# Residual halves of every third FFN weight unit built by a ScalarE negation and an accumulating GpSimd DMA instead of a VectorE subtract

A Trainium2 kernel in raw Bass, reviewed for correctness before it was run.

## The reference

~~~python
import math
import jax, jax.numpy as jnp
from jax import lax
import numpy as np
D_MODEL = 1024
BATCH = 1
SEQ = 256
DEPTH = 2
N_MIXERS = 2
MIX_WIDTH = 2 * D_MODEL
EPS = 1e-6
MEM_LEN = 256
MEM_HEADS = 4
MEM_WIDTH = MIX_WIDTH // 4
MEM_HEAD_DIM = MEM_WIDTH // MEM_HEADS
SSD_HEAD_DIM = 64
SSD_INNER = MIX_WIDTH - MEM_WIDTH
SSD_HEADS = SSD_INNER // SSD_HEAD_DIM
SSD_GROUPS = 4
SSD_HEADS_PER_GROUP = SSD_HEADS // SSD_GROUPS
SSD_STATE = 128
SSD_CONV = 4
SSD_CHUNK = 128
SSD_CONV_DIM = SSD_INNER + 2 * SSD_GROUPS * SSD_STATE
SSD_IN = SSD_INNER + SSD_CONV_DIM + SSD_HEADS + MEM_WIDTH
SB_HEAD_DIM = 128
SB_WIDTH = MIX_WIDTH - MEM_WIDTH
SB_HEADS = SB_WIDTH // SB_HEAD_DIM
SB_BLOCK = 128
SB_IN = 3 * SB_WIDTH + MEM_WIDTH
FFN_HIDDEN = ((-(-8 * D_MODEL // 3) + 255) // 256) * 256
N_SSD_LAYERS = (DEPTH + 1) // 2
N_SB_LAYERS = DEPTH // 2
kernel_name = "hybrid_ssd_stickbreak_memxattn_trunk"
def _rmsnorm(x, g):
    xf = x.astype(jnp.float32)
    y = xf * lax.rsqrt(jnp.mean(xf * xf, axis=-1, keepdims=True) + EPS)
    return (y * g.astype(jnp.float32)).astype(x.dtype)
def _swiglu(h, w_gate_up, w_down):
    g, u = jnp.split(h @ w_gate_up, 2, axis=-1)
    return (jax.nn.silu(g) * u) @ w_down
def _memory_attention(q, mem_n, w_kv, q_g, k_g):
    b, s = q.shape[:2]
    m = mem_n.shape[1]
    q = _rmsnorm(q.reshape(b, s, MEM_HEADS, MEM_HEAD_DIM), q_g)
    k, v = jnp.split(mem_n @ w_kv, 2, axis=-1)
    k = _rmsnorm(k.reshape(b, m, MEM_HEADS, MEM_HEAD_DIM), k_g)
    v = v.reshape(b, m, MEM_HEADS, MEM_HEAD_DIM)
    scores = jnp.einsum("bshd,bmhd->bhsm", q, k).astype(jnp.float32) * (MEM_HEAD_DIM ** -0.5)
    p = jax.nn.softmax(scores, axis=-1).astype(v.dtype)
    o = jnp.einsum("bhsm,bmhd->bshd", p, v)
    return o.reshape(b, s, MEM_WIDTH)
def _causal_depthwise_conv(u, w, bias):
    c = u.shape[-1]
    out = lax.conv_general_dilated(
        u, w[:, None, :].astype(u.dtype), window_strides=(1,),
        padding=[(SSD_CONV - 1, 0)], dimension_numbers=("NWC", "WIO", "NWC"),
        feature_group_count=c)
    return out + bias
def _ssd_chunked(xs, dt, a, bm, cm):
    b, s = xs.shape[:2]
    nc = s // SSD_CHUNK
    L, G, R, P, N = SSD_CHUNK, SSD_GROUPS, SSD_HEADS_PER_GROUP, SSD_HEAD_DIM, SSD_STATE
    f32 = jnp.float32
    xdt = (xs.astype(f32) * dt[..., None]).reshape(b, nc, L, G, R, P)
    da = (dt * a).reshape(b, nc, L, G, R)
    bm = bm.astype(f32).reshape(b, nc, L, G, N)
    cm = cm.astype(f32).reshape(b, nc, L, G, N)
    cs = jnp.cumsum(da, axis=2)
    causal = jnp.tril(jnp.ones((L, L), dtype=bool))[:, :, None, None]
    seg = jnp.where(causal, cs[:, :, :, None] - cs[:, :, None, :], -jnp.inf)
    w_intra = jnp.einsum("bclgn,bcsgn->bclsg", cm, bm)[..., None] * jnp.exp(seg)
    y_diag = jnp.einsum("bclsgr,bcsgrp->bclgrp", w_intra, xdt)
    decay_to_end = jnp.exp(cs[:, :, -1:] - cs)
    chunk_states = jnp.einsum("bclgn,bclgr,bclgrp->bcgrpn", bm, decay_to_end, xdt)
    chunk_decay = jnp.exp(cs[:, :, -1])
    def step(state, inp):
        st, dec = inp
        return state * dec[..., None, None] + st, state
    h0 = jnp.zeros((b, G, R, P, N), f32)
    _, h_in = lax.scan(step, h0, (jnp.moveaxis(chunk_states, 1, 0), jnp.moveaxis(chunk_decay, 1, 0)))
    h_in = jnp.moveaxis(h_in, 0, 1)
    y_off = jnp.einsum("bclgn,bcgrpn->bclgrp", cm, h_in) * jnp.exp(cs)[..., None]
    return (y_diag + y_off).reshape(b, s, SSD_HEADS, P)
def _ssd_mix(h, mem_n, w_in, conv_w, conv_b, dt_bias, a_log, d_skip, norm_g, w_out,
             mem_w_kv, mq_g, mk_g):
    b, s, _ = h.shape
    proj = h @ w_in
    z, xbc, dt_raw, q_mem = jnp.split(
        proj, [SSD_INNER, SSD_INNER + SSD_CONV_DIM, SSD_INNER + SSD_CONV_DIM + SSD_HEADS], axis=-1)
    xbc = jax.nn.silu(_causal_depthwise_conv(xbc, conv_w, conv_b))
    xs, bm, cm = jnp.split(xbc, [SSD_INNER, SSD_INNER + SSD_GROUPS * SSD_STATE], axis=-1)
    dt = jax.nn.softplus(dt_raw.astype(jnp.float32) + dt_bias.astype(jnp.float32))
    a = -jnp.exp(a_log.astype(jnp.float32))
    xs = xs.reshape(b, s, SSD_HEADS, SSD_HEAD_DIM)
    y = _ssd_chunked(xs, dt, a,
                     bm.reshape(b, s, SSD_GROUPS, SSD_STATE),
                     cm.reshape(b, s, SSD_GROUPS, SSD_STATE))
    y = y + d_skip.astype(jnp.float32)[:, None] * xs.astype(jnp.float32)
    y = y.reshape(b, s, SSD_INNER) * jax.nn.silu(z.astype(jnp.float32))
    gs = SSD_INNER // SSD_GROUPS
    y = _rmsnorm(y.reshape(b, s, SSD_GROUPS, gs), norm_g.reshape(SSD_GROUPS, gs))
    y = y.reshape(b, s, SSD_INNER).astype(h.dtype)
    o_mem = _memory_attention(q_mem, mem_n, mem_w_kv, mq_g, mk_g)
    return jnp.concatenate([y, o_mem], axis=-1) @ w_out
def _stick_breaking(q, k, v):
    seq = q.shape[1]
    scale = SB_HEAD_DIM ** -0.5
    outs = []
    for blk in range(seq // SB_BLOCK):
        t0 = blk * SB_BLOCK
        end = t0 + SB_BLOCK
        qb, kb, vb = q[:, t0:end], k[:, :end], v[:, :end]
        z = jnp.einsum("bthd,bshd->bhts", qb, kb).astype(jnp.float32) * scale
        causal = jnp.arange(end)[None, :] < jnp.arange(t0, end)[:, None]
        log_1m = jnp.where(causal, jax.nn.log_sigmoid(-z), 0.0)
        log_survive = lax.cumsum(log_1m, axis=3, reverse=True) - log_1m
        w = jnp.where(causal, jnp.exp(jax.nn.log_sigmoid(z) + log_survive), 0.0)
        outs.append(jnp.einsum("bhts,bshd->bthd", w.astype(vb.dtype), vb))
    return jnp.concatenate(outs, axis=1)
def _sb_mix(h, mem_n, w_in, q_g, k_g, w_out, mem_w_kv, mq_g, mk_g):
    b, s, _ = h.shape
    q, k, v, q_mem = jnp.split(h @ w_in, [SB_WIDTH, 2 * SB_WIDTH, 3 * SB_WIDTH], axis=-1)
    shp = (b, s, SB_HEADS, SB_HEAD_DIM)
    q = _rmsnorm(q.reshape(shp), q_g)
    k = _rmsnorm(k.reshape(shp), k_g)
    o = _stick_breaking(q, k, v.reshape(shp)).reshape(b, s, SB_WIDTH)
    o_mem = _memory_attention(q_mem, mem_n, mem_w_kv, mq_g, mk_g)
    return jnp.concatenate([o, o_mem], axis=-1) @ w_out
def setup_inputs(seed: int = 0) -> dict:
    key = jax.random.key(seed)
    ks = jax.random.split(key, 24)
    nrm = jax.random.normal
    res_scale = 1.0 / math.sqrt(2 * DEPTH)
    dt = jnp.exp(jax.random.uniform(ks[10], (N_SSD_LAYERS, SSD_HEADS))
                 * (math.log(0.1) - math.log(0.001)) + math.log(0.001))
    return {
        "x": nrm(ks[0], (BATCH, SEQ, D_MODEL), jnp.float32),
        "mem": nrm(ks[1], (BATCH, MEM_LEN, D_MODEL), jnp.float32),
        "mix_norm_g": 1.0 + 0.02 * nrm(ks[2], (DEPTH, D_MODEL)),
        "ffn_norm_g": 1.0 + 0.02 * nrm(ks[3], (DEPTH, D_MODEL)),
        "mem_norm_g": 1.0 + 0.02 * nrm(ks[4], (D_MODEL,)),
        "mem_w_kv": nrm(ks[5], (DEPTH, D_MODEL, 2 * MEM_WIDTH)) * D_MODEL ** -0.5,
        "mem_q_norm_g": 1.0 + 0.02 * nrm(ks[6], (DEPTH, MEM_HEAD_DIM)),
        "mem_k_norm_g": 1.0 + 0.02 * nrm(ks[7], (DEPTH, MEM_HEAD_DIM)),
        "ssd_w_in": nrm(ks[8], (N_SSD_LAYERS, D_MODEL, SSD_IN)) * D_MODEL ** -0.5,
        "ssd_conv_w": nrm(ks[9], (N_SSD_LAYERS, SSD_CONV, SSD_CONV_DIM)) * SSD_CONV ** -0.5,
        "ssd_conv_b": 0.02 * nrm(ks[11], (N_SSD_LAYERS, SSD_CONV_DIM)),
        "ssd_dt_bias": dt + jnp.log(-jnp.expm1(-dt)),
        "ssd_a_log": jnp.log(jax.random.uniform(ks[12], (N_SSD_LAYERS, SSD_HEADS), minval=1.0, maxval=16.0)),
        "ssd_d": 1.0 + 0.02 * nrm(ks[13], (N_SSD_LAYERS, SSD_HEADS)),
        "ssd_norm_g": 1.0 + 0.02 * nrm(ks[14], (N_SSD_LAYERS, SSD_INNER)),
        "ssd_w_out": nrm(ks[15], (N_SSD_LAYERS, MIX_WIDTH, D_MODEL)) * MIX_WIDTH ** -0.5 * res_scale,
        "sb_w_in": nrm(ks[16], (N_SB_LAYERS, D_MODEL, SB_IN)) * D_MODEL ** -0.5,
        "sb_q_norm_g": 1.0 + 0.02 * nrm(ks[17], (N_SB_LAYERS, SB_HEAD_DIM)),
        "sb_k_norm_g": 1.0 + 0.02 * nrm(ks[18], (N_SB_LAYERS, SB_HEAD_DIM)),
        "sb_w_out": nrm(ks[19], (N_SB_LAYERS, MIX_WIDTH, D_MODEL)) * MIX_WIDTH ** -0.5 * res_scale,
        "ffn_w_gate_up": nrm(ks[20], (DEPTH, D_MODEL, 2 * FFN_HIDDEN)) * D_MODEL ** -0.5,
        "ffn_w_down": nrm(ks[21], (DEPTH, FFN_HIDDEN, D_MODEL)) * FFN_HIDDEN ** -0.5 * res_scale,
    }
def reference(x, mem, mix_norm_g, ffn_norm_g, mem_norm_g, mem_w_kv, mem_q_norm_g, mem_k_norm_g,
              ssd_w_in, ssd_conv_w, ssd_conv_b, ssd_dt_bias, ssd_a_log, ssd_d, ssd_norm_g, ssd_w_out,
              sb_w_in, sb_q_norm_g, sb_k_norm_g, sb_w_out, ffn_w_gate_up, ffn_w_down):
    mem_n = _rmsnorm(mem, mem_norm_g)
    for i in range(DEPTH):
        j = i // N_MIXERS
        h = _rmsnorm(x, mix_norm_g[i])
        if i % N_MIXERS == 0:
            mix = _ssd_mix(h, mem_n, ssd_w_in[j], ssd_conv_w[j], ssd_conv_b[j], ssd_dt_bias[j],
                           ssd_a_log[j], ssd_d[j], ssd_norm_g[j], ssd_w_out[j],
                           mem_w_kv[i], mem_q_norm_g[i], mem_k_norm_g[i])
        else:
            mix = _sb_mix(h, mem_n, sb_w_in[j], sb_q_norm_g[j], sb_k_norm_g[j], sb_w_out[j],
                          mem_w_kv[i], mem_q_norm_g[i], mem_k_norm_g[i])
        x = x + mix
        x = x + _swiglu(_rmsnorm(x, ffn_norm_g[i]), ffn_w_gate_up[i], ffn_w_down[i])
    return x
_drawn_inputs = setup_inputs
def setup_inputs(seed=0):
    import zlib
    import numpy as np
    out = dict(_drawn_inputs(seed))
    spreads = {}
    factors = {'mix_norm_g': 3.895,
     'ffn_norm_g': 5.524,
     'mem_norm_g': 8.0,
     'mem_q_norm_g': 8.0,
     'mem_k_norm_g': 8.0,
     'ssd_conv_b': 4.892,
     'ssd_d': 180.96,
     'ssd_norm_g': 6.254,
     'sb_q_norm_g': 93.487,
     'sb_k_norm_g': 35.147}
    for name, (base, spread) in spreads.items():
        noise = np.random.default_rng([zlib.crc32(name.encode()), seed]).standard_normal(out[name].shape)
        drawn = base * np.exp(spread * noise) if base else spread * noise
        out[name] = __import__('jax').numpy.asarray(drawn.astype(out[name].dtype))
    for name, factor in factors.items():
        out[name] = (out[name] * factor).astype(out[name].dtype)
    return out
~~~

## The kernel before

This version passed the check below.

Parts that the change does not touch are left out, as marked.

~~~python
from contextlib import ExitStack
import concourse.bass as bass
from concourse import mybir
P = 128
SEQ, D, MEM = 256, 1024, 256
TOK = SEQ // P
KT = D // P
MIX = 2 * D
MEM_W = MIX // 4
MEM_HEADS = 4
INNER = MIX - MEM_W
GROUPS, STATE, HP = 4, 128, 64
HEADS = INNER // HP
HPG = HEADS // GROUPS
GW = INNER // GROUPS
CONV = 4
CONV_DIM = INNER + 2 * GROUPS * STATE
SB_HEADS = INNER // P
FFN = ((-(-8 * D // 3) + 255) // 256) * 256
EPS = 1e-6
FT = CONV_DIM // P
MT = MIX // P
HT = FFN // P
SCALE = float(P) ** -0.5
RING = 4
COLS = 512
UNIT_KT = 4
QM0 = INNER + CONV_DIM
DTQ = (HEADS + MEM_W) // 2
XB = INNER
# ... lines 31 to 37 left out
FFN_BLOCKS = FFN // 256
OUT0_ROWS = [12, 0, 14, 2, 4, 6, 8, 10]
OUT1_ROWS = [12, 14, 0, 2, 4, 6, 8, 10]
DOWN_ROWS = list(range(0, HT, 2))
# ... lines 42 to 49 left out
UNITS = U_DOWN1 + len(DOWN_ROWS)
U_SEG = 17
# ... lines 52 to 59 left out
GC = [(g, c) for g in range(GROUPS) for c in range(TOK)]
HEAD_NORMS = ["qm0", "km0", "km1", "qm1", "k0", "k1", "k2", "q0", "q1", "q2"]
PLAN = {u: [] for u in range(-1, UNITS)}
# ... lines 63 to 148 left out
NO_BANK = ("gate", "silu", "seg", "segm", "pn", "dt", "memnorm", "sps", "zd", "hn")
EARLY, MIDDLE = ("seg", "pn", "zd", "sps", "hn"), ("segm",)
USES = {s: i for i, s in enumerate(s for u in sorted(PLAN) for s in PLAN[u] if s[0] not in NO_BANK)}
NAT = {"qm0": ("hT", "qm0", 1), "B": ("xb", 0, 1), "C": ("xb", 1, 1), "xs0": ("xb", 2, 1),
       "xs1": ("xb", 3, 1), "xs2": ("xb", 4, 1), "km0": ("hT", "km0", 1), "km1": ("hT", "km1", 1)}
NAT.update({n: ("hT", n, 1) for n in ("qm1", "k0", "k1", "k2", "q0", "q1", "q2")})
NAT_ORDER = list(NAT)
assert HEAD_NORMS == [n for n in NAT_ORDER if n[0] in "kq"]
CONV_TILES = [12, 16, 0, 4, 8]
def trunk(nc, x, mem, mix_norm_g, ffn_norm_g, mem_norm_g, mem_w_kv, mem_q_norm_g, mem_k_norm_g,
# ... lines 159 to 161 left out
    ACT, ALU, AX = mybir.ActivationFunctionType, mybir.AluOpType, mybir.AxisListType
    ctx = ExitStack()
    with ctx:
        def sb(name, shape, dt=F):
            return ctx.enter_context(nc.sbuf_tensor(name, shape, dt))
        def under(specs):
            guards = [nc.sbuf_tensor(*s) for s in specs]
# ... lines 169 to 172 left out
        UW = UNIT_KT * COLS
        raw = under([(f"raw{i}", [P, UW], F) for i in range(RING)])
        lo = [sb(f"lo{i}", [P, UW], R) for i in range(RING)]
        hi = [sb(f"hi{i}", [P, UW], R) for i in range(RING)]
        aT_hi = sb("aT_hi", [P, KT, SEQ], R)
        aT_lo = sb("aT_lo", [P, KT, SEQ], R)
# ... lines 179 to 189 left out
        ROWS_A, ROWS_B = 80 + 20 + 8, 16 + 12 + 6
# ... lines 191 to 239 left out
        acc = [[ctx.enter_context(nc.psum_tensor(f"acc{i}{j}", [P, COLS], F)) for j in range(2)]
               for i in range(2)]
        bank = [ctx.enter_context(nc.psum_tensor(f"bank{i}", [P, COLS], F)) for i in range(4)]
        cs_rows = nc.dram_tensor("cs_rows", (TOK * GROUPS, HPG * P), F, kind="Internal").ap()
        sems = {}
        def S(name):
            if name not in sems:
                sems[name] = ctx.enter_context(nc.semaphore(name))
            return sems[name]
        raw_landed = [S(f"raw_landed{i}") for i in range(RING)]
        hi_ready, lo_ready, unit_used = S("hi_ready"), S("lo_ready"), S("unit_used")
        acc_done = S("acc_done")
        acc_free = [S(f"acc_free{i}") for i in range(2)]
        bank_full = [S(f"bank_full{i}") for i in range(4)]
        bank_read = [S(f"bank_read{i}") for i in range(4)]
        def col_unit(w, c0, width, half):
            rows = w[half * UNIT_KT * P:(half + 1) * UNIT_KT * P, c0:c0 + width]
            return rows.rearrange("(t p) n -> p t n", p=P)
        def gate_up_unit(l, j, half):
            return [col_unit(ffn_w_gate_up[l], g * FFN + j * 256, 256, half) for g in range(2)]
        def row_unit(w, kt):
            return w[kt * P:(kt + 2) * P, :].rearrange("(t p) n -> p t n", p=P)
        SRC = []
        for name, c0, width in IN0:
            w = mem_w_kv[int(name[2])] if name[1:2] == "m" else ssd_w_in[0]
            SRC += [(col_unit(w, c0, width, h), UNIT_KT * width) for h in range(2)]
        SRC += [(row_unit(ssd_w_out[0], kt), UW) for kt in OUT0_ROWS]
        SRC += [(gate_up_unit(0, j, h), UW) for j in range(FFN_BLOCKS) for h in range(2)]
        SRC += [(row_unit(ffn_w_down[0], kt), UW) for kt in DOWN_ROWS]
        SRC += [(col_unit(sb_w_in[0], c0, w_, h), UNIT_KT * w_) for _, c0, w_ in IN1 for h in range(2)]
        SRC += [(row_unit(sb_w_out[0], kt), UW) for kt in OUT1_ROWS]
        SRC += [(gate_up_unit(1, j, h), UW) for j in range(FFN_BLOCKS) for h in range(2)]
        SRC += [(row_unit(ffn_w_down[1], kt), UW) for kt in DOWN_ROWS]
        LANDED = []
        for u, (src, _) in enumerate(SRC):
            LANDED.append((LANDED[u - RING] if u >= RING else 0) + 16 * (2 if isinstance(src, list) else 1))
        ENDS = {}
        for i, (name, _, width) in enumerate(IN0):
            ENDS[U_IN0 + 2 * i + 1] = ("block", A_IN0 + i, name, width)
        for i, (name, _, width) in enumerate(IN1):
            ENDS[U_IN1 + 2 * i + 1] = ("block", A_IN1 + i, name, width)
        for l, (u, a) in enumerate(((U_FFN0, A_FFN0), (U_FFN1, A_FFN1))):
            for j in range(FFN_BLOCKS):
                ENDS[u + 2 * j + 1] = ("ffn", a + j, l, j)
        for i, (u, a) in enumerate(((U_FFN0, A_OUT0), (U_IN1, A_DOWN0), (U_FFN1, A_OUT1), (UNITS, A_DOWN1))):
            ENDS[u - 1] = ("rows", a, i)
        done_before, total = {}, 0
        for u in sorted(ENDS):
            kind, a = ENDS[u][:2]
            done_before[a] = total
            total += 3 if kind == "rows" else 1
        def wait_acc(eng, u, j, rows_j=None):
            kind, a = ENDS[u][:2]
            if j == (3 if kind == "rows" else 1):
                eng.wait_ge(unit_used, u + 1)
            else:
                eng.wait_ge(acc_done, done_before[a] + j + 1)
        ROWS_AT = [A_OUT0, A_DOWN0, A_OUT1, A_DOWN1]
        MODE = {}
        for i, a0 in enumerate(ROWS_AT):
            for t in range(TOK):
                MODE[a0 + t] = ("rows", i, t)
        col_free = {}
        n_col = [0, 0]
        for a in range(A_DOWN1 + 2):
            if a not in MODE:
                n_col[a % 2] += TOK
            col_free[a] = n_col[a % 2]
        def wait_acc_read(eng, a, j):
            eng.wait_ge(acc_free[a % 2], col_free[a] - TOK + j + 1)
        def T(step):
            return bank[USES[step] % 4]
        def wait_full(eng, step):
            eng.wait_ge(bank_full[USES[step] % 4], USES[step] // 4 + 1)
        def wait_read(eng, step):
            eng.wait_ge(bank_read[USES[step] % 4], USES[step] // 4 + 1)
        def filled(step, ins):
            ins.then_inc(bank_full[USES[step] % 4], 1)
        def read(step, ins):
            ins.then_inc(bank_read[USES[step] % 4], 1)
        BLOCK_ACC = {n: A_IN0 + i for i, (n, _, _) in enumerate(IN0)}
        BLOCK_ACC.update({n: A_IN1 + i for i, (n, _, _) in enumerate(IN1)})
        def natb(name):
            return nat[NAT_ORDER.index(name) % 2]
        def each(ap, n):
            return ap.unsqueeze(2).broadcast_to([P, ap.shape[1], n])
        def whole(ap, k):
            return ap.unsqueeze(1).broadcast_to([P, k, ap.shape[1]])
        def heads_of(c, g, n=HPG, first=0):
            at = c * HEADS + g * HPG + first
# ... lines 330 to 334 left out
        MIX_G = ROWS_A + ROWS_B
        XT_GAIN = [MIX_G, ROWS_A, MIX_G + KT, ROWS_A + KT, 100]
        NORM_G = ROWS_A + 16
        MQ, MK, SQ_, SK_ = ROWS_A + 28, ROWS_A + 30, ROWS_A + 32, ROWS_A + 33
# ... lines 339 to 346 left out
        SC_ORDER = [(l, hp, t) for l in range(2) for hp in range(2) for t in range(TOK)]
        block = ctx.enter_context(nc.Block())
        @block.sync
        def _(sp):
# ... lines 351 to 366 left out
            for u in range(UNITS):
                if u in (0, 2):
                    x_in(u // 2)
                if u == RING + 3:
                    for t in range(TOK):
                        sp.dma_start(memn[:, t, :], mem[0, t * P:(t + 1) * P, :]).then_inc(S("mem_landed"), 16)
                src, n = SRC[u]
                if u >= RING:
                    sp.wait_ge(unit_used, u - RING + 1)
                srcs = src if isinstance(src, list) else [src]
                dst = raw[u % RING][:, 0:n].rearrange("p (t g n) -> p t g n", t=srcs[0].shape[1], g=len(srcs))
                for g, part in enumerate(srcs):
                    sp.dma_start(dst[:, :, g, :], part).then_inc(raw_landed[u % RING], 16)
                if u == 8 + RING:
                    cs_out()
                if U_SEG - 1 <= u - RING < U_SEG - 1 + len(GC):
                    decays_in(u - RING - U_SEG + 1)
        @block.gpsimd
        def _(pool):
            nc.gpsimd.memset(ones[:], 1.0).then_inc(S("ones_made"), 1)
            pool.wait_ge(S("ones_made"), 1)
            for m, op, cm, step in ((ident, ALU.is_equal, 1, -1), (tle, ALU.is_ge, -1, 1),
                                    (tlt, ALU.is_gt, -1, 1), (tgt, ALU.is_gt, 1, -1)):
                nc.gpsimd.affine_select(out=m[:], in_=ones[:], compare_op=op, fill=0.0, base=0,
                                        pattern=[[step, P]], channel_multiplier=cm).then_inc(S("masks"), 1)
            for i, (full, rounded) in enumerate(((tgt, tgt_r), (ones, ones_r))):
                pool.wait_ge(S("masks"), 4 + i)
                nc.gpsimd.tensor_copy(rounded[:], full[:]).then_inc(S("masks"), 1)
            rows = [(0, 0, ssd_conv_w[0].rearrange("j (f p) -> (j f) p", p=P)),
# ... lines 396 to 400 left out
            for b, r, v in rows:
                pool.dma_start(vrow[r:r + v.shape[0], b, :], v).then_inc(S("vectors_landed"), 16)
            for dst, v in ((bias_b, ssd_dt_bias), (alog_b, ssd_a_log), (d_b, ssd_d)):
                pool.dma_start(dst, v.broadcast_to([P, HEADS])).then_inc(S("head_vectors_landed"), 16)
            nc.gpsimd.memset(xpad[:].rearrange("p c h n -> p (c h n)"), 0.0).then_inc(S("xpad_clear"), 1)
            pool.wait_ge(S("xpad_clear"), 1)
            def scan_inputs(g, c):
                if g == 0 and c == 0:
                    for j in range(3):
                        for t in range(TOK):
                            wait_read(pool, ("xsn", j, t))
                    pool.wait_ge(S("dtdte"), 1)
                if g:
                    wait_full(pool, ("yd", g - 1, c))
                xg = y[:, c, g * GW:(g + 1) * GW].rearrange("p (j e n) -> p j e n", e=2, n=HP)
                xp = xpad[:, c].rearrange("p (j e) n -> p j e n", e=2)
                dg = dt[:, heads_of(c, g)].rearrange("p (j e) -> p j e", e=2)
                for e in range(2):
                    last = nc.gpsimd.tensor_tensor(xp[:, :, e, e * HP:(e + 1) * HP], xg[:, :, e, :],
                                                   each(dg[:, :, e], HP), ALU.mult)
                last.then_inc(S("xpad"), 1)
                if c == 0:
                    if g:
                        wait_full(pool, ("st", g - 1))
                    nc.gpsimd.tensor_tensor(xdte[:].rearrange("p (h n) -> p h n", n=HP),
                                            y[:, 0, g * GW:(g + 1) * GW].rearrange("p (h n) -> p h n", n=HP),
                                            each(dte[:, heads_of(0, g)], HP), ALU.mult).then_inc(S("xdte"), 1)
                pool.wait_ge(S("xpad"), 2 * g + c + 1)
                pool.wait_ge(S("xdte"), g + 1)
                yg = y[:, c, g * GW:(g + 1) * GW].rearrange("p (h n) -> p h n", n=HP)
                nc.gpsimd.tensor_tensor(yg, yg, each(d_b[:, heads_of(0, g)], HP), ALU.mult).then_inc(S("skip"), 1)
            def diag_mask(v):
                return nc.gpsimd.tensor_tensor(v, v, whole(tlt[:], 2), ALU.mult)
            for u in range(-1, UNITS):
                for step in PLAN[u]:
                    kind = step[0]
                    if kind == "seg":
                        scan_inputs(step[1], step[2])
                    elif kind == "yo":
                        g = step[1]
                        wait_read(pool, ("yd", g, 1))
                        wait_read(pool, step)
                        yg = y[:, 1, g * GW:(g + 1) * GW]
                        nc.gpsimd.tensor_tensor(yg, yg, yoff[:], ALU.add).then_inc(S("y_whole"), 1)
                    elif kind == "zd":
                        wait_read(pool, ("z", step[1]))
                        diag_mask(spb[:, step[1] % 2].rearrange("p (b t) -> p b t", t=P)[:, 0:3:2, :]).then_inc(
                            S("sp_masked"), 1)
                    elif kind == "C":
                        pool.wait_ge(S("w_exp"), step[1] + 1)
                        diag_mask(weights(step[1])[:, :, 0:P]).then_inc(S("w_masked"), 1)
        @block.scalar
        def _(act):
            made = [0]
            def link(ins):
                made[0] += 1
                ins.then_inc(S("act_seq"), 1)
                act.wait_ge(S("act_seq"), made[0])
            def f(out_, in_, func=ACT.Copy, **k):
                return nc.scalar.activation(out_, in_, func, **k)
            act.dma_start(vrow[0:16, 2, :], mix_norm_g.rearrange("l (f p) -> (l f) p", p=P)).then_inc(S("gain_landed"), 16)
            act.preload_act_table_set("natural_log_exp_and_others")
            split_at = [0]
            def split_to(u):
                while split_at[0] < min(u, UNITS):
                    v = split_at[0]
                    n = SRC[v][1]
                    act.wait_ge(raw_landed[v % RING], LANDED[v])
                    f(hi[v % RING][:, 0:n], raw[v % RING][:, 0:n]).then_inc(hi_ready, 1)
                    split_at[0] += 1
            ssq_sums = [0]
            def sum_squares(p, src):
                i = ssq_sums[0]
                for t in range(TOK):
                    f(sq[:], src[:, t, :], ACT.Square, accum_out=ssq_x[:, t:t + 1]).then_inc(S("x_ssq"), 1)
                    act.wait_ge(S("x_ssq"), TOK * i + t + 1)
                ssq_sums[0] += 1
            def end_block(u, a, name, width):
                rs = rstd_x[4 if name[1:2] == "m" and name[0] in "kv" else (0 if u < U_OUT0 else 2)]
                if name == "dtq0":
                    act.wait_ge(S("rstd"), 1)
                if name == "km0":
                    act.wait_ge(S("rstd"), 2)
                if name == "qm1":
                    act.wait_ge(S("rstd"), 4)
                if name in NAT_ORDER and NAT_ORDER.index(name) >= 2:
                    wait_full(act, NAT[NAT_ORDER[NAT_ORDER.index(name) - 2]])
                for t in range(TOK):
                    wait_acc(act, u, t)
                    ps, r = acc[a % 2][t], rs[:, t:t + 1]
                    if name == "dtq0":
                        link(f(dtv[:, t * HEADS:(t + 1) * HEADS], ps[:, 0:HEADS], scale=r))
                        last = f(natb("qm0")[:, t, 0:width - HEADS], ps[:, HEADS:width], scale=r)
                    elif name == "dtq1":
                        last = f(natb("qm0")[:, t, DTQ - HEADS:MEM_W], ps[:, 0:width], scale=r)
                    elif name[0] == "z":
                        j = int(name[1])
                        last = f(zs[:, t, j * COLS:(j + 1) * COLS], ps[:], ACT.Silu if j else ACT.Copy, scale=r)
                    elif name[:2] == "vm":
                        last = f(vm[int(name[2])][:, t, :], ps[:], scale=r)
                    elif name[0] == "v":
                        j = int(name[1])
                        last = f(vn[:, t, j * COLS:(j + 1) * COLS], ps[:], scale=r)
                    else:
                        last = f(natb(name)[:, t, :], ps[:], scale=r)
                    last.then_inc(acc_free[a % 2], 1)
                name = "qm0" if name == "dtq1" else name
                if name in HEAD_NORMS:
                    i = HEAD_NORMS.index(name)
                    wait_acc_read(act, a, 1)
                    wait_acc_read(act, a - 1, 1)
# ... lines 512 to 514 left out
            def dt_scan():
                act.wait_ge(S("dt_biased"), 1)
                link(f(dta, dtv, ACT.Abs))
                link(f(dta, dta, ACT.Exp, scale=-1.0))
                f(dta, dta, ACT.Ln, bias=1.0).then_inc(S("dt_log"), 1)
                act.wait_ge(S("head_vectors_landed"), 48)
                f(alog_b, alog_b, ACT.Exp).then_inc(S("dt_log"), 1)
            def step_xT(step):
                i = xt_index(step)
                mem_ = step[0] == "memT"
                t, h = step[-2:]
                dst = (mT_hi if mem_ else aT_hi)[:, 4 * h:4 * h + 4, t * P:(t + 1) * P]
                act.wait_ge(S("hg"), i + 1)
                f(dst, hg[i % 2]).then_inc(S("aT_hi"), 1)
            def conv_first(i, h):
                step, n = ("xb", i, h), 2 * i + h
# ... lines 531 to 534 left out
                for q in range(2):
                    last = f(conv[n % 2][:, q, :], T(step)[:, q * SEQ:(q + 1) * SEQ], ACT.Identity,
                             scale=conv_w(3, ft + q), bias=conv_b(ft + q))
                last.then_inc(S("conv_first"), 1)
            def conv_silu(i, h):
                wait_read(act, ("xb", i, h))
                if i >= 3 and h == 0:
                    wait_full(act, ("xsn", i - 3, 1))
                dst = bcT[:, 4 * i + 2 * h:4 * i + 2 * h + 2, :] if i < 2 else xsT[:, 2 * h:2 * h + 2, :]
                f(dst, conv[h][:], ACT.Silu).then_inc(S("conv_silu"), 1)
            def steps(step):
                kind = step[0]
# ... lines 547 to 557 left out
                elif kind == "hT":
                    _, name, h = step
                    if name[:2] == "qm":
                        l = int(name[2])
                        dst, gain = qmT(l, 2 * h), vcol[:, MQ + l:MQ + l + 1]
                    elif name[:2] == "km":
                        l = int(name[2])
                        dst, gain = kmT[l][:, 2 * h:2 * h + 2, :], vcol[:, MK + l:MK + l + 1]
                    else:
                        base = 4 * int(name[1]) + 2 * h
                        dst = (qT if name[0] == "q" else kT)[:, base:base + 2, :]
                        gain = gq_scaled if name[0] == "q" else vcol[:, SK_:SK_ + 1]
                    wait_full(act, step)
                    read(step, f(dst.rearrange("p h t -> p (h t)"), T(step)[:], scale=gain))
                elif kind == "xb":
                    conv_first(step[1], step[2])
# ... lines 574 to 643 left out
                elif kind == "z":
# ... lines 645 to 653 left out
                    for h in pair:
                        last = f(abuf[:, h % 2], abuf[:, h % 2], ACT.Exp, scale=-1.0)
                    link(last)
                    for h in pair:
# ... lines 658 to 668 left out
            for u in range(-1, UNITS):
                if ("xT", 0, 0, 0) in PLAN[u] or u in ENDS and ENDS[u][0] == "rows":
# ... lines 671 to 686 left out
                    else:
                        i = ENDS[u][2]
                        act.wait_ge(S("x_added"), 4 * (i + 1))
                        sum_squares(i + 1, xr)
                    if u in (U_FFN0 - 1, U_FFN1 - 1):
                        act.preload_act_table_set("silu_and_others")
                    continue
                for step in PLAN[u]:
                    if step[0] in EARLY:
# ... lines 696 to 700 left out
                if u in ENDS:
# ... lines 702 to 704 left out
                    elif kind == "ffn":
                        l, j = ENDS[u][2:]
                        if j == 0:
                            act.wait_ge(S("rstd"), 3 + 2 * l)
                        for t in range(TOK):
                            wait_acc(act, u, t)
                            f(sg[:, j % 2, t, :], acc[a % 2][t][:, 0:256], ACT.Silu,
                              scale=rstd_x[2 * l + 1][:, t:t + 1]).then_inc(S("gate_silu"), 1)
                for step in PLAN[u]:
                    if step[0] not in EARLY + MIDDLE:
                        steps(step)
            for t in range(TOK):
                for h in range(2):
                    act.wait_ge(S("x_added"), 13 + 2 * t + h)
                    c = slice(h * COLS, (h + 1) * COLS)
                    act.dma_start(out[0, t * P:(t + 1) * P, c], xr[:, t, c]).then_inc(S("out_written"), 16)
            act.wait_ge(S("out_written"), 64)
        @block.vector
        def _(dve):
            made = [0]
            def link(ins):
                made[0] += 1
                ins.then_inc(S("dve_seq"), 1)
                dve.wait_ge(S("dve_seq"), made[0])
            v = nc.vector
            split_at = [0]
            def split_to(u):
                while split_at[0] < min(u, UNITS):
                    w = split_at[0]
                    n = SRC[w][1]
                    dve.wait_ge(hi_ready, w + 1)
                    v.tensor_tensor(lo[w % RING][:, 0:n], raw[w % RING][:, 0:n],
                                    hi[w % RING][:, 0:n].bitcast(F), ALU.subtract).then_inc(lo_ready, 1)
                    split_at[0] += 1
            def rsqrt(dst, ssq, n, count, done, nth):
                a, h, t = v8[:, 0:n], h8[:, 0:n], t8[:, 0:n]
                link(v.tensor_scalar(a, ssq, 1.0 / count, EPS, ALU.mult, ALU.add))
                link(v.tensor_scalar(t.bitcast(I32), a.bitcast(I32), 1, None, ALU.logical_shift_right))
                link(v.tensor_scalar(h, a, -0.5, None, ALU.mult))
                link(v.tensor_scalar(dst.bitcast(I32), t.bitcast(I32), -1.0, float(0x5f3759df), ALU.mult, ALU.add))
                for i in range(3):
                    link(v.tensor_tensor(t, dst, dst, ALU.mult))
                    link(v.tensor_tensor(t, t, h, ALU.mult))
                    last = v.scalar_tensor_tensor(dst, t, 1.5, dst, ALU.add, ALU.mult)
                    if i < 2:
                        link(last)
                last.then_inc(done, 1)
                dve.wait_ge(done, nth)
            def row_norm(p, i):
                dve.wait_ge(S("x_ssq"), TOK * i)
                rsqrt(rstd_x[p], ssq_x, 2, D, S("rstd"), i)
            def input_tile(first):
                halves = [first[:-1] + (h,) for h in range(2)]
                mem_, t = first[0] == "memT", first[-2]
                for h, step in enumerate(halves):
                    g0 = XT_GAIN[4 if mem_ else step[1]] + 4 * h
                    wait_full(dve, step)
                    v.tensor_tensor(hg[h], T(step)[:].rearrange("p (k t) -> p k t", k=4),
                                    each(vcol[:, g0:g0 + 4], P), ALU.mult).then_inc(S("hg"), 1)
                for h, step in enumerate(halves):
                    sl = (slice(None), slice(4 * h, 4 * h + 4), slice(t * P, (t + 1) * P))
                    dve.wait_ge(S("aT_hi"), xt_index(step) + 1)
                    read(step, v.tensor_tensor((mT_lo if mem_ else aT_lo)[sl], hg[h],
                                               (mT_hi if mem_ else aT_hi)[sl].bitcast(F), ALU.subtract))
            def steps(step):
# ... lines 770 to 784 left out
                elif kind == "dt":
# ... lines 786 to 788 left out
                    b2 = dtv.rearrange("p (t h) -> p t h", t=TOK)
                    v.tensor_tensor(b2, b2, whole(bias_b, TOK), ALU.add).then_inc(S("dt_biased"), 1)
                    dve.wait_ge(S("dt_log"), 2)
                    link(v.scalar_tensor_tensor(dt, dtv, 0.0, dta, ALU.max, ALU.add))
                    v.scalar_tensor_tensor(da.rearrange("p (t h) -> p t h", t=TOK),
                                           dt.rearrange("p (t h) -> p t h", t=TOK), -1.0,
# ... lines 795 to 801 left out
                elif kind == "xb":
# ... lines 803 to 806 left out
                    for tap in (1, 2, 3):
                        for q in range(2):
                            c_ = conv[n % 2][:, q, tap:SEQ]
                            last = v.scalar_tensor_tensor(c_, T(step)[:, q * SEQ:(q + 1) * SEQ - tap],
                                                          conv_w(3 - tap, ft + q), c_, ALU.mult, ALU.add)
                            if tap == 3 and q == 1:
                                read(step, last)
# ... lines 814 to 838 left out
                elif kind == "yd":
# ... lines 840 to 842 left out
                    dve.wait_ge(S("skip"), 2 * g + c + 1)
                    read(step, v.tensor_tensor(yg, T(step)[:, 0:GW], yg, ALU.add))
                elif kind == "yo":
                    g = step[1]
# ... lines 847 to 904 left out
                elif kind == "ffnT":
                    _, l, j = step
                    dve.wait_ge(S("uT_hi"), FFN_BLOCKS * l + j + 1)
                    s = slice(2 * j, 2 * j + 2)
                    read(step, v.tensor_tensor(uT_lo[:, s, :].rearrange("p k t -> p (k t)"), T(step)[:],
                                               uT_hi[:, s, :].bitcast(F).rearrange("p k t -> p (k t)"),
                                               ALU.subtract))
                elif kind == "zd":
# ... lines 913 to 920 left out
                    link(v.scalar_tensor_tensor(lsb[:, h % 4], ps, 0.0, l1, ALU.min, ALU.subtract))
                    read(step, v.scalar_tensor_tensor(spb[:, h % 2], ps, 0.0, l1, ALU.max, ALU.add))
                elif kind == "C":
                    w = weights(step[1])
                    n = w.shape[2]
                    wait_full(dve, step)
                    read(step, v.tensor_tensor(w, w, T(step)[:, 0:2 * n].rearrange("p (h t) -> p h t", t=n),
# ... lines 928 to 939 left out
            def head_norm(name):
                i = HEAD_NORMS.index(name)
                dve.wait_ge(S("squares"), i + 1)
                link(v.reduce_sum(ssq8, sq[:].rearrange("p (h n) -> p h n", n=P), axis=AX.X))
# ... lines 944 to 946 left out
            for u in range(-1, UNITS):
                rows = u in ENDS and ENDS[u][0] == "rows"
                if u == -1 or rows:
# ... lines 950 to 954 left out
                    for t in range(TOK):
                        for h in range(2 if rows else 0):
                            wait_acc(dve, u, 2 * t + h)
                            xs_ = xr[:, t, h * COLS:(h + 1) * COLS]
                            v.tensor_tensor(xs_, acc[(ENDS[u][1] + t) % 2][h][:], xs_,
                                            ALU.add).then_inc(S("x_added"), 1)
                        if rows:
                            split_to(u + 2 + t)
                        if u < UNITS - 1:
                            input_tile(("xT", i, t, 0))
                        if not rows:
                            split_to(u + 3 + t)
                    if u < UNITS - 1:
                        split_to(u + 4)
                        row_norm(i, i + 2 if i else 1)
                    continue
                for step in PLAN[u]:
                    if step[0] in EARLY:
# ... lines 973 to 977 left out
                if u in ENDS:
                    kind, a = ENDS[u][:2]
                    name = ENDS[u][2]
                    if kind == "ffn":
                        l, j = ENDS[u][2:]
                        n = FFN_BLOCKS * l + j
                        if j >= 2:
                            wait_full(dve, ("ffnT", l, j - 2))
# ... lines 986 to 990 left out
                for step in PLAN[u]:
                    if step[0] not in EARLY + MIDDLE:
                        steps(step)
        @block.tensor
        def _(pe):
            mm = nc.tensor.matmul
            def begin(step):
                i = USES[step]
                if i >= 4:
                    pe.wait_ge(bank_read[i % 4], i // 4)
                return bank[i % 4]
            def tr(dst, src):
                return nc.tensor.transpose(dst, src, ident[:])
            def products(ps, stat_hi, stat_lo, mov_hi, mov_lo, first, last):
                mm(ps, stat_hi, mov_lo, start=first, stop=False)
                mm(ps, stat_hi, mov_hi, start=False, stop=False)
                return mm(ps, stat_lo, mov_hi, start=False, stop=last)
            def wait_acc_free(a, j):
                b = a - 2
                if b < 0:
                    return
                if b in MODE:
                    _, i, t = MODE[b]
                    pe.wait_ge(S("x_added"), 4 * i + 2 * t + j + 1)
                else:
                    wait_acc_read(pe, b, j)
            def col_products(u, a, half, t, width, act_hi, act_lo):
                s = u % RING
                pe.wait_ge(lo_ready, u + 1)
                if half == 0:
                    wait_acc_free(a, t)
                for k in range(UNIT_KT):
                    kt = half * UNIT_KT + k
                    tt, w = slice(t * P, (t + 1) * P), slice(k * width, (k + 1) * width)
                    last = products(acc[a % 2][t][:, 0:width], act_hi[:, kt, tt], act_lo[:, kt, tt],
                                    hi[s][:, w], lo[s][:, w], kt == 0, kt == KT - 1)
                return last
            def row_products(u, a, kt0, t, first, final, act_hi, act_lo):
                s = u % RING
                pe.wait_ge(lo_ready, u + 1)
                for h in range(2):
                    if first:
                        wait_acc_free(a + t, h)
                    for k in range(2):
                        tt, w = slice(t * P, (t + 1) * P), slice(k * D + h * COLS, k * D + (h + 1) * COLS)
                        last = products(acc[(a + t) % 2][h][:], act_hi[:, kt0 + k, tt], act_lo[:, kt0 + k, tt],
                                        hi[s][:, w], lo[s][:, w], first and k == 0, final and k == 1)
                    if final and (t, h) != (1, 1):
                        last.then_inc(acc_done, 1)
                return last
            def steps(step):
                kind = step[0]
                if kind in NO_BANK:
                    return
                b = begin(step)
                if kind == "par" and step[1] == 0:
                    pe.wait_ge(S("gain_landed"), 16)
                    pe.wait_ge(S("masks"), 4)
                    last = nc.tensor.transpose(b[:, 0:16], vrow[0:16, 2, :], ident[0:16, 0:16])
                elif kind == "par":
                    pe.wait_ge(S("vectors_landed"), 144)
                    pe.wait_ge(S("masks"), 4)
                    nc.tensor.transpose(b[:, 0:ROWS_A], vrow[0:ROWS_A, 0, :], ident[0:ROWS_A, 0:ROWS_A])
                    last = nc.tensor.transpose(b[:, P:P + ROWS_B], vrow[0:ROWS_B, 1, :], ident[0:ROWS_B, 0:ROWS_B])
                elif kind == "xT":
                    _, p, t, h = step
                    if p == 0:
# ... lines 1058 to 1074 left out
                elif kind == "hT":
                    _, name, h = step
                    pe.wait_ge(S("nat_normed"), HEAD_NORMS.index(name) + 1)
                    for q in range(2):
                        for t in range(TOK):
# ... lines 1080 to 1194 left out
            def inputs_ready(p, t):
                for h in range(2):
                    wait_read(pe, ("memT", t, h) if p == 4 else ("xT", p, t, h))
            def column_phase(u0, a0, p, widths, memory=()):
                for i, width in enumerate(widths):
                    u, a = u0 + 2 * i, a0 + i
# ... lines 1201 to 1218 left out
                    for half in range(2):
# ... lines 1220 to 1223 left out
                        for step in PLAN[u + half]:
                            steps(step)
            def row_phase(u0, a0, p, rows, needs, act_hi, act_lo):
                def part(i, t):
                    return row_products(u0 + i, a0, rows[i], t, i == 0, i == len(rows) - 1, act_hi, act_lo)
                n = len(rows)
                for i in range(n - 2):
                    for step in needs(rows[i]):
                        wait_read(pe, step)
                    part(i, 0)
                    part(i, 1).then_inc(unit_used, 1)
                    for step in PLAN[u0 + i]:
                        steps(step)
                for i in (n - 2, n - 1):
                    for step in needs(rows[i]):
                        wait_read(pe, step)
                    part(i, 0)
                part(n - 2, 1).then_inc(unit_used, 1)
                for h in range(2 if p else 0):
                    steps(("xT", p, 0, h))
                part(n - 1, 1).then_inc(unit_used, 1)
            def keep_warm(n):
                for _ in range(n):
# ... lines 1247 to 1264 left out
_INS = ["x", "mem", "mix_norm_g", "ffn_norm_g", "mem_norm_g", "mem_w_kv", "mem_q_norm_g", "mem_k_norm_g",
        "ssd_w_in", "ssd_conv_w", "ssd_conv_b", "ssd_dt_bias", "ssd_a_log", "ssd_d", "ssd_norm_g", "ssd_w_out",
        "sb_w_in", "sb_q_norm_g", "sb_k_norm_g", "sb_w_out", "ffn_w_gate_up", "ffn_w_down"]
def kernel(**inputs):
# ... lines 1269 to 1273 left out
    for name in _INS:
        a = np.ascontiguousarray(inputs[name])
        arrays[f"in_{name}"] = a
        args.append(nc.dram_tensor(f"in_{name}", a.shape, mybir.dt.from_np(a.dtype), kind="ExternalInput").ap())
    out = nc.dram_tensor("out", (1, SEQ, D), mybir.dt.float32, kind="ExternalOutput").ap()
# ... lines 1279 to 1281 left out
~~~

## The change

Each weight unit is split into a rounded `hi` and a residual `lo = raw - hi`, and VectorE forms every residual. For every third unit of the two FFN phases the change moves that work off VectorE. ScalarE writes `-hi` into the `lo` slot, and a GpSimd-queue DMA with `accum_op=ALU.add` adds the weight from DRAM onto it. TensorE then waits on a new semaphore, `lo_added`, for those units and on a renumbered `lo_ready` for the rest.

~~~diff
--- before.py
+++ after.py
@@ -272,8 +272,18 @@
         SRC += [(row_unit(ffn_w_down[1], kt), UW) for kt in DOWN_ROWS]
         LANDED = []
         for u, (src, _) in enumerate(SRC):
             LANDED.append((LANDED[u - RING] if u >= RING else 0) + 16 * (2 if isinstance(src, list) else 1))
+        ADDED = [u for u0 in (U_FFN0, U_FFN1) for u in range(u0 + 2, u0 + 2 * FFN_BLOCKS + len(DOWN_ROWS), 3)]
+        ADDED_AT = {}
+        for u in ADDED:
+            src = SRC[u][0]
+            ADDED_AT[u] = sum(16 * (2 if isinstance(SRC[w][0], list) else 1) for w in ADDED if w <= u)
+        def wait_lo(eng, u):
+            if u in ADDED_AT:
+                eng.wait_ge(S("lo_added"), ADDED_AT[u])
+            else:
+                eng.wait_ge(lo_ready, sum(w not in ADDED_AT for w in range(u + 1)))
         ENDS = {}
         for i, (name, _, width) in enumerate(IN0):
             ENDS[U_IN0 + 2 * i + 1] = ("block", A_IN0 + i, name, width)
         for i, (name, _, width) in enumerate(IN1):
@@ -430,9 +440,18 @@
                 yg = y[:, c, g * GW:(g + 1) * GW].rearrange("p (h n) -> p h n", n=HP)
                 nc.gpsimd.tensor_tensor(yg, yg, each(d_b[:, heads_of(0, g)], HP), ALU.mult).then_inc(S("skip"), 1)
             def diag_mask(v):
                 return nc.gpsimd.tensor_tensor(v, v, whole(tlt[:], 2), ALU.mult)
+            def add_weights(w):
+                pool.wait_ge(S("minus_hi"), ADDED.index(w) + 1)
+                src, n = SRC[w]
+                srcs = src if isinstance(src, list) else [src]
+                dst = lo[w % RING][:, 0:n].rearrange("p (t g n) -> p t g n", t=srcs[0].shape[1], g=len(srcs))
+                for g, part in enumerate(srcs):
+                    pool.dma_start(dst[:, :, g, :], part, accum_op=ALU.add).then_inc(S("lo_added"), 16)
             for u in range(-1, UNITS):
+                if u + 3 in ADDED_AT:
+                    add_weights(u + 3)
                 for step in PLAN[u]:
                     kind = step[0]
                     if kind == "seg":
                         scan_inputs(step[1], step[2])
@@ -466,8 +485,11 @@
                     v = split_at[0]
                     n = SRC[v][1]
                     act.wait_ge(raw_landed[v % RING], LANDED[v])
                     f(hi[v % RING][:, 0:n], raw[v % RING][:, 0:n]).then_inc(hi_ready, 1)
+                    if v in ADDED_AT:
+                        act.wait_ge(hi_ready, v + 1)
+                        f(lo[v % RING][:, 0:n], hi[v % RING][:, 0:n].bitcast(F), scale=-1.0).then_inc(S("minus_hi"), 1)
                     split_at[0] += 1
             ssq_sums = [0]
             def sum_squares(p, src):
                 i = ssq_sums[0]
@@ -731,8 +753,11 @@
             def split_to(u):
                 while split_at[0] < min(u, UNITS):
                     w = split_at[0]
                     n = SRC[w][1]
+                    if w in ADDED_AT:
+                        split_at[0] += 1
+                        continue
                     dve.wait_ge(hi_ready, w + 1)
                     v.tensor_tensor(lo[w % RING][:, 0:n], raw[w % RING][:, 0:n],
                                     hi[w % RING][:, 0:n].bitcast(F), ALU.subtract).then_inc(lo_ready, 1)
                     split_at[0] += 1
@@ -1015,9 +1040,9 @@
                 else:
                     wait_acc_read(pe, b, j)
             def col_products(u, a, half, t, width, act_hi, act_lo):
                 s = u % RING
-                pe.wait_ge(lo_ready, u + 1)
+                wait_lo(pe, u)
                 if half == 0:
                     wait_acc_free(a, t)
                 for k in range(UNIT_KT):
                     kt = half * UNIT_KT + k
@@ -1026,9 +1051,9 @@
                                     hi[s][:, w], lo[s][:, w], kt == 0, kt == KT - 1)
                 return last
             def row_products(u, a, kt0, t, first, final, act_hi, act_lo):
                 s = u % RING
-                pe.wait_ge(lo_ready, u + 1)
+                wait_lo(pe, u)
                 for h in range(2):
                     if first:
                         wait_acc_free(a + t, h)
                     for k in range(2):
~~~

## The check

The check is the build for the chip, then a run in the instruction-level simulator with its race detector on. The run must end, and the outputs must be finite and agree with the reference within bounds. The ways it can end:

A. it passes
B. a data race: two accesses to the same memory (SBUF, PSUM or DRAM) that nothing orders, a PSUM bank conflict among them
C. a semaphore race: a wait that different increments can meet, or an increment or clear that is not ordered with a wait and can change what the wait sees
D. deadlock or hang: instructions wait on each other for ever, whether the build finds the cycle, the simulator stops, or the run times out
E. NaN or inf turns up in an output or on the way
F. wrong values: finite, but they differ from the reference by more than the check allows
G. a read of memory that was never written or still holds another tile's data, or an access out of bounds
H. the build refuses the kernel: no space, an operand or instruction that the hardware rules do not allow, or a check of the builder such as low-precision accumulation
I. the chip stops the program with an error

## The review, before the run

**Which units.** FFN is 2816, so `FFN_BLOCKS` is 11 and `DOWN_ROWS` has 11 entries, which makes 33 units per layer. `ADDED` takes offsets 2, 5, ..., 32. Seven are gate/up units with two DMAs each, and four are down units with one. `ADDED_AT` therefore runs 32, 64, 96, ..., cumulative over both layers, on one semaphore.

**`lo_added`, the least trusted place.** Pool issues the DMAs for unit w in `add_weights(w)` and never waits for them to land. TensorE waits `lo_added >= ADDED_AT[w]`. This is sound only if the DMAs of w+3 cannot be in flight until that wait has passed or the DMAs of w are known to have landed, so the chain to their issue matters.
- Pool waits for `minus_hi` of w+3.
- ScalarE writes that after `raw_landed` of w+3.
- SP loads unit w+3 after `unit_used >= (w+3)-4+1 = w`, which says only that units up to w-1 are finished.

TensorE may still be waiting for unit w at that point. The ScalarE `split_to` call sits in lines not shown. The `u + 3` in the Pool loop and VectorE's `split_to(u + 4)` let one only guess when unit w+3 is split relative to trip w's `ENDS` wait. With w = U_FFN0+2, the preceding `ENDS` wait is for U_FFN0+1, which reaches `unit_used >= w` and no further. Offset 2 is a first half, so it has no `ENDS` wait of its own. Pool steps such as `zd` and `C` belong to the attention phases and should add no wait here.

Take the first pair. The wait for w is 32. Unit w supplies 16+16 and unit w+3 supplies another 16+16, all possibly outstanding unless something in the lines not shown orders the two units. One DMA of w plus one of w+3, or any mixture of partial engine counts, reaches 32. TensorE could then read `lo[s]` while it still holds `-hi`. The Trainium skill's DMA page says that DMAs through one queue are not ordered in completion, and that each in-flight slot needs its own semaphore. The existing `raw_landed[u % RING]` follows that rule, since a slot is reloaded only after `unit_used`. `lo_added` does not. Favourable timing does not create the missing order.

**`lo` slot reuse: safe if the wait is sound.** ScalarE overwrites `lo[v % RING]` after `raw_landed` of v, hence after `unit_used` for v-RING. The next VectorE write into the slot comes after `unit_used` for w.

**`-hi` before the add: safe.** `act.wait_ge(hi_ready, v + 1)` orders the same-engine read of `hi`. `pool.wait_ge(S("minus_hi"), ADDED.index(w) + 1)` orders the DMA, and ScalarE is the only incrementer, in unit order.

**`lo_ready`: safe.** VectorE skips the added units, and `wait_lo` counts only the others up to and including u. `hi_ready` still counts every unit.

**`raw` reuse: safe.** VectorE no longer reads `raw` for added units. ScalarE's read is covered through `minus_hi`, the DMA, TensorE and `unit_used`.

**Deadlock: none found.** Pool's wait at u = w-3 needs TensorE only for units before w, so no later Pool step is required.

**Shapes: safe.** The destination rearrangement is the one used for `raw`, 4×2×256 for gate/up and 2×1×1024 for down. No element is named twice.

**Legality and numerics.** The DMA page allows accumulation and casts on the GpSimd queue, and a float32r destination counts as a cast. Accumulation combined with a cast is less certain. If the source were rounded before the add, the residual would vanish. If the sum is formed in fp32 first, `raw - hi` is as good as before. ScalarE Copy with `scale=-1.0` on already rounded values is exact.

The strongest suspicion is that the increments of consecutive added units can satisfy each other's waits.

A 0.17, B 0.06, C 0.56, D 0.02, E 0.01, F 0.05, G 0.01, H 0.11, I 0.01.

Forecast: C

## The result

The version failed with a semaphore race.

~~~text
SemaphoreRace: Pool (I-503) increments semaphore 138:lo_added from 240 to 256 and is not ordered after PE (I-5252)'s wait for it >= 240, which can be met by Pool (I-501) (incremented it to 240) and also by this update: on hardware the wait may pass after either.
~~~

## The repair

A later version passed the same check. Against the failing version:

~~~diff
--- before.py
+++ after.py
@@ -271,22 +271,22 @@
         SRC += [(gate_up_unit(1, j, h), UW) for j in range(FFN_BLOCKS) for h in range(2)]
         SRC += [(row_unit(ffn_w_down[1], kt), UW) for kt in DOWN_ROWS]
         LANDED = []
         for u, (src, _) in enumerate(SRC):
             LANDED.append((LANDED[u - RING] if u >= RING else 0) + 16 * (2 if isinstance(src, list) else 1))
         ADDED = [u for u0 in (U_FFN0, U_FFN1) for u in range(u0 + 2, u0 + 2 * FFN_BLOCKS + len(DOWN_ROWS), 3)]
         ADDED_AT = {}
         for u in ADDED:
             src = SRC[u][0]
-            ADDED_AT[u] = sum(16 * (2 if isinstance(SRC[w][0], list) else 1) for w in ADDED if w <= u)
+            ADDED_AT[u] = sum(16 * (2 if isinstance(SRC[w][0], list) else 1) for w in ADDED if w <= u and w % RING == u % RING)
         def wait_lo(eng, u):
             if u in ADDED_AT:
-                eng.wait_ge(S("lo_added"), ADDED_AT[u])
+                eng.wait_ge(S(f"lo_added{u % RING}"), ADDED_AT[u])
             else:
                 eng.wait_ge(lo_ready, sum(w not in ADDED_AT for w in range(u + 1)))
         ENDS = {}
         for i, (name, _, width) in enumerate(IN0):
             ENDS[U_IN0 + 2 * i + 1] = ("block", A_IN0 + i, name, width)
         for i, (name, _, width) in enumerate(IN1):
             ENDS[U_IN1 + 2 * i + 1] = ("block", A_IN1 + i, name, width)
         for l, (u, a) in enumerate(((U_FFN0, A_FFN0), (U_FFN1, A_FFN1))):
             for j in range(FFN_BLOCKS):
@@ -441,19 +441,19 @@
                 nc.gpsimd.tensor_tensor(yg, yg, each(d_b[:, heads_of(0, g)], HP), ALU.mult).then_inc(S("skip"), 1)
             def diag_mask(v):
                 return nc.gpsimd.tensor_tensor(v, v, whole(tlt[:], 2), ALU.mult)
             def add_weights(w):
                 pool.wait_ge(S("minus_hi"), ADDED.index(w) + 1)
                 src, n = SRC[w]
                 srcs = src if isinstance(src, list) else [src]
                 dst = lo[w % RING][:, 0:n].rearrange("p (t g n) -> p t g n", t=srcs[0].shape[1], g=len(srcs))
                 for g, part in enumerate(srcs):
-                    pool.dma_start(dst[:, :, g, :], part, accum_op=ALU.add).then_inc(S("lo_added"), 16)
+                    pool.dma_start(dst[:, :, g, :], part, accum_op=ALU.add).then_inc(S(f"lo_added{w % RING}"), 16)
             for u in range(-1, UNITS):
                 if u + 3 in ADDED_AT:
                     add_weights(u + 3)
                 for step in PLAN[u]:
                     kind = step[0]
                     if kind == "seg":
                         scan_inputs(step[1], step[2])
                     elif kind == "yo":
                         g = step[1]
~~~

## Which parts matter

Each of these was run through the same check:

- only the part of the repair at lines 280 to 283 (from `ADDED_AT[u] = sum(16 * (2 if isinstance(SRC[w][0], list) else 1) for w`) of the failing version: deadlocked ("DeadlockException: Deadlock detected! / simulate(): machine quiescent with 23 timeline(s) still parked — deadlock: /   core 0 I-1000: parked on DeviceAcquire { device: Engine { engine: Activation, component: WAIT_STAGE }, role: OTHER, parts: DeviceParts { mask: 65535, mode: 0 } }")
- only the part of the repair at lines 450 to 450 (from `pool.dma_start(dst[:, :, g, :], part, accum_op=ALU.add).then_inc(S("lo`) of the failing version: deadlocked ("DeadlockException: Deadlock detected! / simulate(): machine quiescent with 23 timeline(s) still parked — deadlock: /   core 0 I-1000: parked on DeviceAcquire { device: Engine { engine: Activation, component: WAIT_STAGE }, role: OTHER, parts: DeviceParts { mask: 65535, mode: 0 } }")

## Why

**The fault.** Every accumulating DMA increments one semaphore:

`pool.dma_start(dst[:, :, g, :], part, accum_op=ALU.add).then_inc(S("lo_added"), 16)`

TensorE waits for cumulative counts on it with `eng.wait_ge(S("lo_added"), ADDED_AT[u])`. Such a wait can pass early if a later unit's DMA can increment the semaphore while the awaited DMA is still in flight. None of the printed lines rules that out for the two units that the tool named.

**The numbers in the message.** `ADDED` takes offsets 2, 5, ..., 32 in each FFN phase. Offsets 2 to 20 are seven gate/up units of 2 × 16, which makes 224. Offset 23 is the first added down unit and brings the count to 240. Offset 26 brings it to 256. So PE's wait for 240 belongs to unit `U_FFN0 + 23`. The increment from 224 to 240 is that unit's own DMA, and the increment from 240 to 256 is the DMA of `U_FFN0 + 26`.

**The missing order.** The chain that leads to the second DMA runs as follows.
- SP loads unit 26 (offsets within the phase) after `sp.wait_ge(unit_used, u - RING + 1)`. That is 26 - 4 + 1 = 23 units of the phase, so units up to offset 22 are finished.
- ScalarE writes `hi` and then `-hi`, and increments `minus_hi`.
- Pool passes `pool.wait_ge(S("minus_hi"), ADDED.index(w) + 1)` and issues the DMA.

None of these visible waits requires PE to have passed its wait for unit 23. Both DMAs can be in flight together, and increments from unit 26 can stand in for missing ones from unit 23. This is what the tool reports: the wait "can be met by Pool (I-501)" and "also by this update".

**What removes it.** The repair gives each ring slot its own semaphore, `lo_added{u % RING}`, and counts only units with the same residue. Added units lie 3 apart, so within a phase the same residue returns after 12 units. Any two units of one slot are at least 4 apart. For a successor w + 4 or later, SP's wait needs `unit_used` to be at least w + 1, which PE raises only after its wait for w and the matmuls of w. From there the order runs through `raw_landed`, `minus_hi` and Pool's wait to the DMA. This is a cure: increments of different units can no longer meet each other's waits. The two DMAs of one gate/up unit still share a semaphore, but PE waits for their full count.

**Which lines are needed.** Each part alone deadlocked.
- With only lines 280 to 283, PE waits on `lo_added{u % RING}` while the DMA still increments `lo_added`.
- With only line 450, the DMA increments the per-slot semaphores while PE waits on `lo_added`.

In both cases PE's wait for the first added unit has no incrementer at all, and later work on other engines stalls behind it. The parked Activation instruction that the message prints fits a downstream waiter, but the message does not say what it waits for.

`ADDED_AT` and the wait's name were changed in one part, so they were not separated. By arithmetic, keeping the old totals would also hang: offset 5 would wait for 64 on a semaphore that has received 32 by then (not run).

The ScalarE negation, the `minus_hi` waits, VectorE's skip and the `lo_ready` renumbering stand unchanged in the passing version. The repair did not have to touch them.

**Not settled.** The tool named the pair at 240, although the earlier pairs share the same scheme. Whether left-out ScalarE lines order those earlier pairs, or they merely were not reported first, is not shown.

## On a chip

Yes, it could do harm: the Trainium skill's page on DMA bandwidth and descriptors says that two DMAs in flight on one semaphore can let a wait pass before the earlier one has fully landed, and reports stale reads from this on trn2. By the code, TensorE would then read parts of `lo` that still hold `-hi`, which cancels the `act_hi` × `hi` term there and gives wrong sums with no error. No run above shows it happening, and it depends on timing.

## The review in hindsight

The forecast was right. The deciding step was to ask what Pool must have seen before it issues the DMA of w+3: SP's wait "says only that units up to w-1 are finished", so both DMAs can be outstanding on one cumulative semaphore. The contrast with `raw_landed[u % RING]` pointed straight at the form of the repair.

One weakness is the choice of example. The review worked the first gate/up pair, at 32, and leaned on a guess about when ScalarE's left-out `split_to` call runs relative to the `ENDS` waits. The tool named the pair at 240, in the down rows. There `ENDS` has an entry only at the last unit of the phase, so the middle rows give less occasion for an ordering wait. The review's own totals, seven units of 32 and then units of 16, would have reached 240 and 256. The doubt about casting and accumulating into a float32r tile was raised without being closed. The later version keeps that DMA and passes the check.

## What to carry to other kernels

When DMAs for successive ring units share one semaphore with cumulative thresholds, trace what must have happened before the next unit's DMA is issued. If that chain passes through neither the consumer's wait for the previous unit nor the completion of that unit's DMA, the two can be in flight together and the wait is ambiguous. One semaphore per ring slot cured it here, where a slot's reload already waits for its consumer; check that order, and that the consumer waits for the slot's full count, before relying on it elsewhere. Rename the increment and the wait and recount the thresholds together: each half of this repair alone deadlocked.
